# Reworked schedule of weight loads, bias-row traffic, low-part splits and the second norm's sum of squares across SP, PE, ACT, Pool and DVE

A Trainium2 kernel in raw Bass, reviewed for correctness before it was run.

## The reference

~~~python
import math
import jax
import jax.numpy as jnp
from jax import lax
import numpy as np
D_MODEL = 1024
BATCH = 1
SEQ = 256
DEPTH = 1
A_HEADS = 8
A_HEAD_DIM = 64
A_WIDTH = A_HEADS * A_HEAD_DIM
MOBA_BLOCK = 256
MOBA_TOPK = 3
MOBA_Q_CHUNK = 32
REL_BUCKETS = 32
REL_MAX_DIST = 128
B_HEADS = 8
B_HEAD_DIM = 64
B_WIDTH = B_HEADS * B_HEAD_DIM
DECAY_LORA = 64
AAA_LORA = 64
GATE_LORA = 160
GN_EPS = 64e-5
COL_A = 3 * A_WIDTH
COL_B = 3 * B_WIDTH + DECAY_LORA + AAA_LORA + GATE_LORA
COL_G = 2 * D_MODEL
TOTAL_IN = COL_A + COL_B + COL_G
PEER_HEADS = 8
PEER_NKEYS = 128
PEER_EXPERTS = PEER_NKEYS * PEER_NKEYS
PEER_TOPK = 16
PEER_QDIM = 256
PEER_HALF = PEER_QDIM // 2
PEER_CHUNK = 128
RMS_EPS = 1e-6
NEG = -1e30
kernel_name = 'moba_rwkv7_peer_hybrid'
def rmsnorm(x, g):
    xf = x.astype(jnp.float32)
    y = xf * lax.rsqrt(jnp.mean(xf * xf, axis=-1, keepdims=True) + RMS_EPS)
    return (y * g.astype(jnp.float32)).astype(x.dtype)
def rel_bucket(dist):
    n = jnp.maximum(dist, 0)
    max_exact = REL_BUCKETS // 2
    nf = jnp.maximum(n, 1).astype(jnp.float32)
    large = max_exact + (jnp.log(nf / max_exact) / math.log(REL_MAX_DIST / max_exact)
                         * (REL_BUCKETS - max_exact)).astype(jnp.int32)
    large = jnp.minimum(large, REL_BUCKETS - 1)
    return jnp.where(n < max_exact, n, large)
def moba_attention(q, k, v, rel_bias):
    bsz, seq, heads, hd = q.shape
    n_blocks = -(-seq // MOBA_BLOCK)
    seq_pad = n_blocks * MOBA_BLOCK
    padw = ((0, 0), (0, seq_pad - seq), (0, 0), (0, 0))
    qh = jnp.pad(q, padw).transpose(0, 2, 1, 3)
    kh = jnp.pad(k, padw).transpose(0, 2, 1, 3)
    vh = jnp.pad(v, padw).transpose(0, 2, 1, 3)
    kb = kh.reshape(bsz, heads, n_blocks, MOBA_BLOCK, hd)
    vb = vh.reshape(bsz, heads, n_blocks, MOBA_BLOCK, hd)
    kbar = jnp.mean(kb.astype(jnp.float32), axis=3).astype(q.dtype)
    n_sel = min(MOBA_TOPK, n_blocks)
    scale = 1.0 / math.sqrt(hd)
    b_ix = jnp.arange(bsz)[:, None, None, None]
    h_ix = jnp.arange(heads)[None, :, None, None]
    blk_pos = jnp.arange(MOBA_BLOCK)
    def one_chunk(c):
        q0 = c * MOBA_Q_CHUNK
        blk = q0 // MOBA_BLOCK
        qc = lax.dynamic_slice_in_dim(qh, q0, MOBA_Q_CHUNK, axis=2)
        qpos = q0 + jnp.arange(MOBA_Q_CHUNK)
        k_own = lax.dynamic_slice_in_dim(kh, blk * MOBA_BLOCK, MOBA_BLOCK, axis=2)
        v_own = lax.dynamic_slice_in_dim(vh, blk * MOBA_BLOCK, MOBA_BLOCK, axis=2)
        dist_own = qpos[:, None] - (blk * MOBA_BLOCK + blk_pos)[None, :]
        s_own = (jnp.einsum('bhqd,bhkd->bhqk', qc, k_own).astype(jnp.float32) * scale
                 + rel_bias[:, rel_bucket(dist_own)].astype(jnp.float32)[None])
        s_own = jnp.where(dist_own >= 0, s_own, NEG)
        gate = jnp.einsum('bhqd,bhnd->bhqn', qc, kbar).astype(jnp.float32)
        gate = jnp.where(jnp.arange(n_blocks) < blk, gate, -jnp.inf)
        _, sel = lax.top_k(gate, n_sel)
        valid = sel < blk
        k_g = kb[b_ix, h_ix, sel]
        v_g = vb[b_ix, h_ix, sel]
        dist_sel = qpos[:, None, None] - (sel[..., None] * MOBA_BLOCK + blk_pos)
        bias_sel = rel_bias[h_ix[..., None], rel_bucket(dist_sel)].astype(jnp.float32)
        s_sel = jnp.einsum('bhqd,bhqnkd->bhqnk', qc, k_g).astype(jnp.float32) * scale + bias_sel
        s_sel = jnp.where(valid[..., None], s_sel, NEG)
        logits = jnp.concatenate(
            [s_own, s_sel.reshape(bsz, heads, MOBA_Q_CHUNK, n_sel * MOBA_BLOCK)], axis=-1)
        p = jax.nn.softmax(logits, axis=-1).astype(v.dtype)
        p_own = p[..., :MOBA_BLOCK]
        p_sel = p[..., MOBA_BLOCK:].reshape(bsz, heads, MOBA_Q_CHUNK, n_sel, MOBA_BLOCK)
        return (jnp.einsum('bhqk,bhkd->bhqd', p_own, v_own)
                + jnp.einsum('bhqnk,bhqnkd->bhqd', p_sel, v_g))
    out = lax.map(one_chunk, jnp.arange(seq_pad // MOBA_Q_CHUNK))
    out = out.transpose(1, 0, 3, 2, 4).reshape(bsz, seq_pad, heads * hd)
    return out[:, :seq]
def rwkv7_time_mix(pb, w0, w_lora_up, a0, a_lora_up, g_lora_up, k_k, k_a, r_k, lnx_g, lnx_b):
    f32 = jnp.float32
    bsz, seq, _ = pb.shape
    o1 = 3 * B_WIDTH
    r, k, v, xw, xa, xg = jnp.split(
        pb, [B_WIDTH, 2 * B_WIDTH, o1, o1 + DECAY_LORA, o1 + DECAY_LORA + AAA_LORA], axis=-1)
    w = -jax.nn.softplus(-(w0 + jnp.tanh(xw) @ w_lora_up).astype(f32)) - 0.5
    decay = jnp.exp(-jnp.exp(w))
    a = jax.nn.sigmoid((a0 + xa @ a_lora_up).astype(f32))
    g = (jax.nn.sigmoid(xg) @ g_lora_up).astype(f32)
    def heads(t):
        return t.astype(f32).reshape(bsz, seq, B_HEADS, B_HEAD_DIM)
    r, k, v, decay, a = heads(r), heads(k), heads(v), heads(decay), heads(a)
    kk = k * k_k.astype(f32).reshape(B_HEADS, B_HEAD_DIM)
    kk = kk / jnp.maximum(jnp.sqrt(jnp.sum(kk * kk, axis=-1, keepdims=True)), 1e-12)
    k = k * (1.0 + (a - 1.0) * k_a.astype(f32).reshape(B_HEADS, B_HEAD_DIM))
    def step(state, inp):
        r_t, w_t, k_t, v_t, kk_t, a_t = inp
        sk = jnp.einsum('bhij,bhj->bhi', state, kk_t)
        state = (state * w_t[:, :, None, :]
                 - sk[..., None] * (kk_t * a_t)[:, :, None, :]
                 + v_t[..., None] * k_t[:, :, None, :])
        return state, jnp.einsum('bhij,bhj->bhi', state, r_t)
    xs = tuple(jnp.moveaxis(t, 1, 0) for t in (r, decay, k, v, kk, a))
    s0 = jnp.zeros((bsz, B_HEADS, B_HEAD_DIM, B_HEAD_DIM), f32)
    _, o = lax.scan(step, s0, xs)
    o = jnp.moveaxis(o, 0, 1)
    mu = jnp.mean(o, axis=-1, keepdims=True)
    var = jnp.mean(jnp.square(o - mu), axis=-1, keepdims=True)
    o = ((o - mu) * lax.rsqrt(var + GN_EPS)).reshape(bsz, seq, B_WIDTH)
    o = o * lnx_g.astype(f32) + lnx_b.astype(f32)
    bonus = (jnp.sum(r * k * r_k.astype(f32), axis=-1, keepdims=True) * v).reshape(bsz, seq, B_WIDTH)
    return ((o + bonus) * g).astype(pb.dtype)
def hybrid_mixer(xn, w_in, rel_bias, rwkv_mu, w0, w_lora_up, a0, a_lora_up, g_lora_up,
                 k_k, k_a, r_k, lnx_g, lnx_b, w_proj_a, w_proj_b, w_out):
    bsz, seq, _ = xn.shape
    p = xn @ w_in
    pa, pb, pg = jnp.split(p, [COL_A, COL_A + COL_B], axis=-1)
    q, k, v = (t.reshape(bsz, seq, A_HEADS, A_HEAD_DIM) for t in jnp.split(pa, 3, axis=-1))
    o_a = moba_attention(q, k, v, rel_bias)
    pb_prev = jnp.pad(pb, ((0, 0), (1, 0), (0, 0)))[:, :seq]
    pb_mix = pb + rwkv_mu * (pb_prev - pb)
    o_b = rwkv7_time_mix(pb_mix, w0, w_lora_up, a0, a_lora_up, g_lora_up,
                         k_k, k_a, r_k, lnx_g, lnx_b)
    gate_a, gate_b = jnp.split(jax.nn.sigmoid(pg.astype(jnp.float32)), 2, axis=-1)
    y = (gate_a * (o_a @ w_proj_a).astype(jnp.float32)
         + gate_b * (o_b @ w_proj_b).astype(jnp.float32))
    return y.astype(xn.dtype) @ w_out
def peer_ffn(xn, peer_wq, peer_subkeys, peer_u, peer_v):
    f32 = jnp.float32
    bsz, seq, d = xn.shape
    n_tok = bsz * seq
    xt = xn.reshape(n_tok, d)
    q = (xt @ peer_wq).reshape(n_tok, PEER_HEADS, 2, PEER_HALF)
    s = jnp.einsum('thpc,hpnc->thpn', q, peer_subkeys).astype(f32)
    top_s, top_i = lax.top_k(s, PEER_TOPK)
    kk2 = PEER_TOPK * PEER_TOPK
    cand_s = (top_s[:, :, 0, :, None] + top_s[:, :, 1, None, :]).reshape(n_tok, PEER_HEADS, kk2)
    cand_i = (top_i[:, :, 0, :, None] * PEER_NKEYS + top_i[:, :, 1, None, :]).reshape(n_tok, PEER_HEADS, kk2)
    best_s, best_pos = lax.top_k(cand_s, PEER_TOPK)
    idx = jnp.take_along_axis(cand_i, best_pos, axis=-1)
    gates = jax.nn.softmax(best_s, axis=-1)
    n_ch = n_tok // PEER_CHUNK
    xr = xt.reshape(n_ch, PEER_CHUNK, d)
    ir = idx.reshape(n_ch, PEER_CHUNK, PEER_HEADS, PEER_TOPK)
    gr = gates.reshape(n_ch, PEER_CHUNK, PEER_HEADS, PEER_TOPK)
    def one_chunk(args):
        xc, ic, gc = args
        u_g = peer_u[ic]
        h = jax.nn.gelu(jnp.einsum('chkd,cd->chk', u_g, xc).astype(f32), approximate=False) * gc
        v_g = peer_v[ic]
        return jnp.einsum('chk,chkd->cd', h.astype(peer_v.dtype), v_g)
    out = lax.map(one_chunk, (xr, ir, gr))
    return out.reshape(bsz, seq, d).astype(xn.dtype)
def setup_inputs(seed: int = 0) -> dict:
    key = jax.random.key(seed)
    ks = jax.random.split(key, 26)
    f32 = jnp.float32
    L = DEPTH
    def nrm(k, shape, scale):
        return jax.random.normal(k, shape, f32) * scale
    ratio = jnp.arange(B_WIDTH, dtype=f32) / (B_WIDTH - 1)
    return {
        'x': nrm(ks[0], (BATCH, SEQ, D_MODEL), 1.0),
        'norm1_g': 1.0 + nrm(ks[1], (L, D_MODEL), 0.02),
        'w_in': nrm(ks[2], (L, D_MODEL, TOTAL_IN), D_MODEL ** -0.5),
        'rwkv_mu': jax.random.uniform(ks[3], (L, COL_B), f32),
        'w0': (-6.5 + 5.0 * ratio ** 0.85)[None, :] + nrm(ks[4], (L, B_WIDTH), 0.1),
        'w_lora_up': nrm(ks[5], (L, DECAY_LORA, B_WIDTH), 0.1),
        'a0': nrm(ks[6], (L, B_WIDTH), 0.1),
        'a_lora_up': nrm(ks[7], (L, AAA_LORA, B_WIDTH), AAA_LORA ** -0.5),
        'g_lora_up': nrm(ks[8], (L, GATE_LORA, B_WIDTH), GATE_LORA ** -0.5),
        'k_k': 0.85 + nrm(ks[9], (L, B_WIDTH), 0.05),
        'k_a': 1.0 + nrm(ks[10], (L, B_WIDTH), 0.05),
        'r_k': nrm(ks[11], (L, B_HEADS, B_HEAD_DIM), 0.1),
        'lnx_g': 1.0 + nrm(ks[12], (L, B_WIDTH), 0.02),
        'lnx_b': nrm(ks[13], (L, B_WIDTH), 0.02),
        'w_proj_a': nrm(ks[14], (L, A_WIDTH, D_MODEL), A_WIDTH ** -0.5),
        'w_proj_b': nrm(ks[15], (L, B_WIDTH, D_MODEL), B_WIDTH ** -0.5),
        'w_out': nrm(ks[16], (L, D_MODEL, D_MODEL), D_MODEL ** -0.5),
        'norm2_g': 1.0 + nrm(ks[17], (L, D_MODEL), 0.02),
        'peer_wq': nrm(ks[18], (L, D_MODEL, PEER_HEADS * PEER_QDIM), D_MODEL ** -0.5),
        'peer_subkeys': nrm(ks[19], (L, PEER_HEADS, 2, PEER_NKEYS, PEER_HALF), PEER_HALF ** -0.5),
        'peer_u': nrm(ks[20], (L, PEER_EXPERTS, D_MODEL), D_MODEL ** -0.5),
        'peer_v': nrm(ks[21], (L, PEER_EXPERTS, D_MODEL), 0.5),
        'rel_bias': nrm(ks[22], (A_HEADS, REL_BUCKETS), 0.5),
        'normf_g': 1.0 + nrm(ks[23], (D_MODEL,), 0.02),
    }
def reference(x, norm1_g, w_in, rwkv_mu, w0, w_lora_up, a0, a_lora_up, g_lora_up, k_k, k_a,
              r_k, lnx_g, lnx_b, w_proj_a, w_proj_b, w_out, norm2_g, peer_wq, peer_subkeys,
              peer_u, peer_v, rel_bias, normf_g):
    h = x
    for l in range(DEPTH):
        xn = rmsnorm(h, norm1_g[l])
        h = h + hybrid_mixer(xn, w_in[l], rel_bias, rwkv_mu[l], w0[l], w_lora_up[l], a0[l],
                             a_lora_up[l], g_lora_up[l], k_k[l], k_a[l], r_k[l], lnx_g[l],
                             lnx_b[l], w_proj_a[l], w_proj_b[l], w_out[l])
        xn = rmsnorm(h, norm2_g[l])
        h = h + peer_ffn(xn, peer_wq[l], peer_subkeys[l], peer_u[l], peer_v[l])
    return rmsnorm(h, normf_g)
_drawn_inputs = setup_inputs
def setup_inputs(seed=0):
    import zlib
    import numpy as np
    out = dict(_drawn_inputs(seed))
    spreads = {}
    factors = {'lnx_g': 2.976, 'lnx_b': 2.873, 'normf_g': 2.902}
    for name, (base, spread) in spreads.items():
        noise = np.random.default_rng([zlib.crc32(name.encode()), seed]).standard_normal(out[name].shape)
        drawn = base * np.exp(spread * noise) if base else spread * noise
        out[name] = jnp.asarray(drawn.astype(out[name].dtype))
    for name, factor in factors.items():
        out[name] = (out[name] * factor).astype(out[name].dtype)
    return out
~~~

## The kernel before

This version passed the check below.

Parts that the change does not touch are left out, as marked.

~~~python
import math
from contextlib import ExitStack
import concourse.bass as bass
from concourse import mybir
F32 = mybir.dt.float32
F32R = mybir.dt.float32r
BF16 = mybir.dt.bfloat16
U32 = mybir.dt.uint32
ALU = mybir.AluOpType
ACT = mybir.ActivationFunctionType
AX_X = mybir.AxisListType.X
P = 128
T = 256
NT = T // P
D = 1024
KT = D // P
HEADS = 8
HD = 64
W = HEADS * HD
CT = W // P
LORA = 64
GLORA = 160
NB_R = 16
NB_IN = 28
NB_GATE = 16
NKEYS = 128
TOPK = 16
RMS_EPS = 1e-6
GN_EPS = 64e-5
NEG = -1e30
LOWEST = -3.0e38
RAW = 4
HALF = NKEYS // 2
PICKS_AT = 12
V_N1, V_N2 = 0, 8
V_W0, V_A0, V_KK, V_KA, V_RK, V_LG, V_LB = 16, 20, 24, 28, 32, 36, 40
V_MU = 44
NMIX = 15
NVEC = V_MU + NMIX
C_ID, C_ONE, C_BLK, C_IOTA, C_M4, C_NM1, C_NM1T, C_LV = 0, 128, 256, 384, 512, 1024, 1152, 1280
LEVELS = [2, 4, 8, 16, 32, 64]
NCONST = C_LV + 128 * len(LEVELS)
def block_program(nc, x, w_in, w_proj, w_out, w_q, u_t, v_t, vecs, gain_row, lora_wa, lora_g, rel_bias_t, bucket_onehot,
                  consts, subkeys_t, out):
    with ExitStack() as ctx:
        def sb(name, shape, dt=F32):
            return ctx.enter_context(nc.sbuf_tensor(name, shape, dt))
        def sem(name):
            return ctx.enter_context(nc.semaphore(name))
# ... lines 50 to 69 left out
        PS = ctx.enter_context(nc.psum_tensor("PS", [P, 8, 512], F32))
        bias_dram = nc.dram_tensor("bias_rows", [HEADS, P, 512], F32, kind="Internal").ap()
# ... lines 72 to 109 left out
        KR = area(R0 + 2048, 2048, CT, 2, T)
# ... lines 111 to 114 left out
        E = area(R0 + 12288, CT * 2 * 129, CT, 2, 129)
# ... lines 116 to 119 left out
        X = area(R0 + 16384, 2048, 16, P)
        XT = area(R0 + 18432, 2048, 16, P)
# ... lines 122 to 124 left out
        ST = area(R0 + 24064, 256, CT, HD)
# ... lines 126 to 130 left out
        S = area(22528, 4096, 2, 16, P)
# ... lines 132 to 180 left out
        o_ps, o_sb, mu_ps, cen_sb, var_ps, ob_made = (sem("o_ps"), sem("o_sb"), sem("mu_ps"), sem("cen_sb"),
                                                      sem("var_ps"), sem("ob_made"))
        y_made, h_made = sem("y_made"), sem("h_made")
        subk_in, score_ps, score_sb = sem("subk_in"), sem("score_ps"), sem("score_sb")
        shift_made, exp_made, picks_made, picks_ps, picks_sb = (sem("shift_made"), sem("exp_made"), sem("picks_made"),
# ... lines 186 to 194 left out
        U_IN, U_PROJ, U_OUT, U_Q, U_U, U_V = 0, 44, 52, 60, 76, 204
        block = ctx.enter_context(nc.Block())
        @block.sync
        def _(sp):
            def load(src, j):
                sp.dma_start(raw[:, j, :], src).then_inc(landed[j], 16)
            sp.dma_start(con[:, 0:C_M4], consts[:, 0:C_M4]).then_inc(const_in, 16)
            for n in range(NT):
                sp.dma_start(xin[:, n, :], x[P * n:P * n + P, :]).then_inc(x_in, 16)
            sp.dma_start(vec[:], vecs).then_inc(const_in, 16)
            for j in range(RAW):
                load(w_in[j], j)
            sp.dma_start(con[:, C_M4:NCONST], consts[:, C_M4:NCONST]).then_inc(mask_in, 16)
            sp.wait_ge(dve_step, REL_ROW)
            for dst, src in ((bonehot[0:33], bucket_onehot), (relb[0:32, 0:8], rel_bias_t), (lwa, lora_wa),
                             (lg0, lora_g[0:P]), (lg1[0:GLORA - P], lora_g[P:GLORA])):
                sp.dma_start(dst, src).then_inc(lora_in, 16)
            for j in range(RAW):
                sp.wait_ge(unit_done, j + 1)
                load(w_in[RAW + j], j)
            sp.wait_ge(rows_sb, 1)
            sp.dma_start(bias_dram, rowsb[0:HEADS, :].unsqueeze(1).to_broadcast([HEADS, P, 512])
                         ).then_inc(rows_out, 16)
            for j in range(RAW):
                sp.wait_ge(unit_done, RAW + j + 1)
                load(w_in[2 * RAW + j], j)
            sp.wait_ge(rows_out, 16)
            for qt, c0, nk in ((0, 0, P), (1, P, T)):
                src = bass.AP(bias_dram.tensor, T - 1 - qt * P, [[511, P], [512 * P, HEADS], [1, nk]])
                sp.dma_start(Sb[:, :, c0:c0 + nk], src).then_inc(bias_in, 16)
            with sp.Fori(3, U_PROJ // 4) as i:
                for j in range(RAW):
                    sp.wait_ge(unit_done, 4 * i + (j - 3))
                    load(w_in[4 * i + j], j)
            for g in range(U_PROJ, U_OUT):
                sp.wait_ge(unit_done, g - 3)
                load(w_proj[g - U_PROJ], g % 4)
            for g in range(U_OUT, U_Q):
                sp.wait_ge(unit_done, g - 3)
                load(w_out[g - U_OUT], g % 4)
            for j in range(RAW):
                sp.wait_ge(unit_done, U_Q + j - 3)
                load(w_q[j], j)
            sp.wait_ge(h_made, 8)
            sp.dma_start(subk, subkeys_t).then_inc(subk_in, 16)
            with sp.Fori(1, 4) as i:
                for j in range(RAW):
                    sp.wait_ge(unit_done, 4 * i + (U_Q + j - 3))
                    load(w_q[4 * i + j], j)
            for j in range(RAW):
                sp.wait_ge(unit_done, U_U + j - 3)
                load(u_t[j], j)
            with sp.Fori(1, 32) as i:
                for j in range(RAW):
                    sp.wait_ge(unit_done, 4 * i + (U_U + j - 3))
                    load(u_t[4 * i + j], j)
            for j in range(RAW):
                sp.wait_ge(unit_done, U_V + j - 3)
                load(v_t[j], j)
            sp.wait_ge(coef_made, HALF + 2)
            sp.dma_start(gain_all, gain_row.to_broadcast([P, D])).then_inc(gain_in, 16)
            with sp.Fori(1, 32) as i:
                for j in range(RAW):
                    sp.wait_ge(unit_done, 4 * i + (U_V + j - 3))
                    load(v_t[4 * i + j], j)
            for n in range(4):
# ... lines 261 to 265 left out
        def _(pe):
            mm = nc.tensor.matmul
            def splits_ready(g, lo_sem, lo_count):
                pe.wait_ge(hi_made, g + 1)
                pe.wait_ge(lo_sem, lo_count)
            def product(ps, s, mh, ml, k0=0, k1=KT, tile_ready=None):
                for k in range(k0, k1):
                    if tile_ready:
# ... lines 274 to 285 left out
            def low_part_made(n):
                def wait(k):
                    if k < XL_POOL:
                        pe.wait_ge(xl_pool, XL_POOL * n + k + 1)
                    else:
                        pe.wait_ge(xl_dve, (KT - XL_POOL) * n + k - XL_POOL + 1)
                return wait
            pe.sem_inc(act_evac, 2)
            pe.sem_inc(hot_ps, 2)
# ... lines 295 to 305 left out
            def first_unit(i, j, tile_ready=None):
                splits_ready(4 * i + j, lo_dve, 4 * i + (j + 1))
                pe.wait_ge(act_evac, 4 * i + (j + 1))
                product(PS[:, j % 2, 0:T], j, xh, xl, tile_ready=tile_ready).then_inc(unit_done, 1)
            for j in range(4):
                first_unit(0, j, None if j else low_part_made(0))
# ... lines 312 to 314 left out
            def in_unit(i, j):
                splits_ready(4 * i + j, lo_pool, 4 * i + (j + 1 - NB_R))
                pe.wait_ge(act_evac, 4 * i + (j + 1))
                product(PS[:, j % 2, 0:T], j, xh, xl).then_inc(unit_done, 1)
            def units(*gs):
                for g in gs:
                    in_unit(g // 4, g % 4)
            units(16, 17, 18, 19, 20, 21)
            pe.wait_ge(lor_act, 3)
            pe.wait_ge(rows_sb, 1)
            for c in range(CT):
                col = slice(P * c, P * c + P)
# ... lines 327 to 334 left out
            units(22, 23, 24, 25, 26, 27)
            def head_sums(bank, src):
                for n in range(NT):
                    for c in range(CT):
# ... lines 339 to 352 left out
            head_sums(2, tmp).then_inc(kk_ss, 1)
            pe.wait_ge(act_evac, 2 + NB_IN)
            for n in range(NT):
                for c in range(CT):
# ... lines 357 to 376 left out
            pe.wait_ge(rkv_made, 2)
            pe.wait_ge(sc_sb, HEADS)
            for bank, src, n in ((6, vB, 0), (7, vB, 1), (2, kh, 0), (3, bh, 0)):
                for c in range(CT):
# ... lines 381 to 400 left out
            pe.wait_ge(p_made, 2)
            pe.wait_ge(act_evac, 2 + NB_IN + 4)
            for h in range(HEADS):
                if h >= 4:
# ... lines 405 to 407 left out
                last.then_inc(pt_ps, 1)
            pe.wait_ge(pt_sb, 2 * HEADS)
            for h in range(HEADS):
                b, c = HD * (h % 2), h // 2
# ... lines 412 to 493 left out
            pe.wait_ge(gn_wide, 1)
            spread_heads(5, osb_flat).then_inc(gn_ps, 1)
            units(43)
            evacs = U_PROJ
            pe.wait_ge(act_evac, 2 + evacs)
            for g in range(U_PROJ, U_OUT):
                splits_ready(g, lo_pool, g + 1 - NB_R)
                if g >= U_PROJ + 2:
                    pe.wait_ge(dve_evac, g - U_PROJ - 1)
                product(PS[:, g % 2, 0:T], g % 4, oh, ol, 0, 4)
                pe.wait_ge(ob_made, 1)
                product(PS[:, g % 2, T:2 * T], g % 4, oh, ol, 4, 8).then_inc(unit_done, 1)
            for g in range(U_OUT, U_Q):
                splits_ready(g, lo_dve, g - 35)
                if g >= U_OUT + 2:
                    pe.wait_ge(h_made, g - U_OUT - 1)
                product(PS[:, g % 2, 0:T], g % 4, xh, xl,
                        tile_ready=(lambda k: pe.wait_ge(y_made, k + 1)) if g == U_OUT else None
                        ).then_inc(unit_done, 1)
            for k in range(KT):
                pe.wait_ge(sq_made, k + 1)
                for t in range(NT):
                    last = mm(PS[:, 2 + t, 0:1], sq[:, k, P * t:P * t + P], ones[:, 0:1], start=(k == 0),
                              stop=(k == KT - 1))
            last.then_inc(ss_made, 1)
            spread_rms(1)
            def query_unit(i, j, tile_ready=None):
                splits_ready(4 * i + (U_Q + j), lo_dve, 4 * i + (U_Q + j - 35))
                pe.wait_ge(act_evac, 4 * i + (U_PROJ + j + 1))
                product(PS[:, j % 2, 0:T], j, xh, xl, tile_ready=tile_ready).then_inc(unit_done, 1)
            for j in range(4):
                query_unit(0, j, None if j else low_part_made(1))
            with pe.Fori(1, 4) as i:
                for j in range(4):
                    query_unit(i, j)
            evacs += 16
            pe.wait_ge(act_evac, evacs + 2)
            pe.wait_ge(subk_in, 16)
            for m in range(8):
                n, q = m // 4, m % 4
                if m >= 4:
                    pe.wait_ge(score_sb, m - 3)
                for u in range(4 * q, 4 * q + 4):
                    last = mm(PS[:, 4 + m % 4, P * (u % 4):P * (u % 4) + P], qT[:, u, P * n:P * n + P], subk[:, u, :],
                              start=True, stop=True)
                last.then_inc(score_ps, 1)
            def expert_unit(i, j):
                splits_ready(4 * i + (U_U + j), lo_pool, 4 * i + (U_OUT - NB_R + j + 1))
                pe.wait_ge(act_evac, 4 * i + (evacs + j + 1))
                product(PS[:, j % 2, 0:T], j, xh, xl).then_inc(unit_done, 1)
            with pe.Fori(0, PICKS_AT + 1) as i:
                for j in range(4):
                    expert_unit(i, j)
            pe.wait_ge(picks_made, 1)
            pe.wait_ge(score_sb, 8)
            for b, src in ((2, i1s), (3, i2s), (4, bvs)):
                for n in range(NT):
                    last = nc.tensor.transpose(PS[:, b, P * n:P * n + P], src[:, n, :], ident)
                last.then_inc(picks_ps, 1)
            with pe.Fori(PICKS_AT + 1, HALF // 4) as i:
                for j in range(4):
                    expert_unit(i, j)
            pe.wait_ge(picks_sb, 3)
            with pe.Fori(HALF // 4, NKEYS // 4) as i:
                for j in range(4):
                    expert_unit(i, j)
# ... lines 560 to 566 left out
            evacs += NKEYS
            pe.wait_ge(act_evac, evacs + 2)
            pe.wait_ge(gates_used, HALF + 2)
            pe.wait_ge(zero_made, 1)
            for b in range(4):
                mm(PS[:, b, :], zeros[:, 0:P], zeros, start=True, stop=False, skip_group_check=True)
                for k in range(4 * (b % 2), 4 * (b % 2) + 4):
                    c = P * (k % 4)
                    mm(PS[:, b, c:c + P], xT[:, k, P * (b // 2):P * (b // 2) + P], ident, start=False, stop=False,
                       skip_group_check=True)
            with pe.Fori(0, NKEYS // 4) as i:
                for j in range(4):
                    splits_ready(4 * i + (U_V + j), lo_dve, 4 * i + (U_U + j - 35))
                    pe.wait_ge(gh_made, 4 * i + (j + 1))
                    pe.wait_ge(gl_made, 4 * i + (j + 1))
                    for b in range(4):
                        o = PS[:, b, :]
                        t = slice(P * (b // 2), P * (b // 2) + P)
                        c = slice(512 * (b % 2), 512 * (b % 2) + 512)
                        mm(o, gh[:, j, t], hi[:, j, c], start=False, stop=False, skip_group_check=True)
                        mm(o, gl[:, j, t], hi[:, j, c], start=False, stop=False, skip_group_check=True)
                        last = mm(o, gh[:, j, t], lo[:, j, c], start=False, stop=False, skip_group_check=True)
                    last.then_inc(unit_done, 1)
            for b in range(4):
                mm(PS[:, b, :], zeros[:, 0:P], zeros, start=False, stop=True,
                   skip_group_check=True).then_inc(acc_done, 1)
        @block.scalar
        def _(act):
            def make_hi(G, j):
                act.wait_ge(landed[j], 16 * G + 16)
                nc.scalar.copy(hi[:, j, :], raw[:, j, :]).then_inc(hi_made, 1)
            def next_hi(G, j):
                make_hi(G if j < 2 else G + 1, (j + 2) % 4)
            def rms_root(n):
                act.wait_ge(inv_made, n + 1)
                nc.scalar.activation(rms[:, 0:2], rms[:, 0:2], ACT.Sqrt).then_inc(root_made, 1)
            def operand_high(n):
                for k in range(KT):
                    act.wait_ge(scaled, KT * n + k + 1)
                    nc.scalar.copy(xh[:, k, :], xn[:, k, :]).then_inc(xh_made, 1)
            act.wait_ge(x_in, 32)
            for n in range(NT):
                nc.scalar.activation(sq.rearrange("p a b -> p (a b)")[:, D * n:D * n + D], xin[:, n, :], ACT.Square,
                                     accum_out=rms[:, n:n + 1]).then_inc(ss_made, 1)
            rms_root(0)
            make_hi(0, 0)
            make_hi(0, 1)
            operand_high(0)
            act.wait_ge(rows_ps, 1)
            nc.scalar.copy(rowsb[0:HEADS, :], PS[0:HEADS, 3, :]).then_inc(rows_sb, 1)
            def in_evac(i, j):
                next_hi(i, j)
                act.wait_ge(unit_done, 4 * i + (j + 1))
                nc.scalar.copy(pT[:, 4 * i + j, :], PS[:, j % 2, 0:T]).then_inc(act_evac, 1)
            def gate_evac(*gs):
                for g in gs:
                    next_hi(g // 4, g % 4)
                    act.wait_ge(unit_done, g + 1)
                    nc.scalar.activation(gates[:, (g - NB_IN - 4) % NB_GATE, :], PS[:, g % 2, 0:T],
                                         ACT.Sigmoid).then_inc(act_evac, 1)
            with act.Fori(0, NB_R // 4 + 1) as i:
                for j in range(4):
                    in_evac(i, j)
# ... lines 630 to 633 left out
            for j in range(2):
                in_evac(NB_R // 4 + 1, j)
            for c in range(CT):
                b = 2 + 3 * (c % 2)
# ... lines 638 to 645 left out
            act.wait_ge(kk_ss, 1)
            nc.scalar.activation(kk_scale, PS[:, 2, 0:16], ACT.Sqrt).then_inc(kk_root, 1)
            act.wait_ge(mid_made, 1)
            for c in range(CT):
# ... lines 650 to 655 left out
            nc.scalar.activation(small[:, 48:52], small[:, 52:56], ACT.Exp).then_inc(e_made, 1)
            for n in range(NT):
                act.wait_ge(vA_ps, n + 1)
                nc.scalar.copy(vtokA[:, n, :], PS[:, 4 + n, :]).then_inc(vA_sb, 1)
# ... lines 660 to 663 left out
            act.wait_ge(sc_max, 2)
            for h in range(HEADS):
                for n, a, b in ((0, 0, P), (1, P, P + T)):
                    nc.scalar.activation(Sb[:, h, a:b], Sb[:, h, a:b], ACT.Exp, bias=small[:, 8 * n + h:8 * n + h + 1],
                                         accum_out=small[:, 16 + 8 * n + h:17 + 8 * n + h]).then_inc(sc_exp, 1)
            for h in range(HEADS):
                act.wait_ge(pt_ps, h + 1)
                nc.scalar.copy(PT01[:, h, :], PS[:, h % 4, 0:T]).then_inc(pt_sb, 1)
                nc.scalar.copy(PT2[:, h, :], PS[:, h % 4, T:T + P]).then_inc(pt_sb, 1)
            gate_evac(32, 33, 34)
            for n in range(4 * (len(LEVELS) - 1)):
                act.wait_ge(flip_ps, n + 1)
                q = n % 4
                nc.scalar.copy(XT[:, 4 * q:4 * q + 4, :].rearrange("p a b -> p (a b)"), PS[:, q, :]).then_inc(flip_sb, 1)
            gate_evac(*range(35, 42))
            act.wait_ge(gn_inv, 1)
            nc.scalar.activation(gn_scale, gn_scale, ACT.Sqrt).then_inc(gn_root, 1)
            gate_evac(42, 43)
            for g in range(U_PROJ, U_Q):
                next_hi(g // 4, g % 4)
                if g >= U_OUT:
                    act.wait_ge(h_made, g - U_OUT + 1)
                    nc.scalar.activation(sq[:, g - U_OUT, :], xT[:, g - U_OUT, :], ACT.Square).then_inc(sq_made, 1)
            rms_root(1)
            operand_high(1)
            with act.Fori(0, 4) as i:
                for j in range(4):
                    next_hi(i + U_Q // 4, j)
                    act.wait_ge(unit_done, 4 * i + (U_Q + j + 1))
                    nc.scalar.copy(qT[:, 4 * i + j, :], PS[:, j % 2, 0:T]).then_inc(act_evac, 1)
            for m in range(8):
                act.wait_ge(score_ps, m + 1)
                nc.scalar.copy(S[:, m // 4, 4 * (m % 4):4 * (m % 4) + 4, :].rearrange("p a b -> p (a b)"),
                               PS[:, 4 + m % 4, :]).then_inc(score_sb, 1)
            nc.scalar.preload_act_table(ACT.Gelu)
            with act.Fori(0, PICKS_AT) as i:
                for j in range(4):
                    next_hi(i + U_U // 4, j)
                    act.wait_ge(unit_done, 4 * i + (U_U + j + 1))
                    nc.scalar.activation(coef[:, 4 * i + j, :], PS[:, j % 2, 0:T], ACT.Gelu).then_inc(act_evac, 1)
            act.wait_ge(shift_made, 2)
            nc.scalar.activation(bvs, bvs, ACT.Exp).then_inc(exp_made, 1)
            nc.scalar.preload_act_table(ACT.Gelu)
            with act.Fori(PICKS_AT, HALF // 4) as i:
                for j in range(4):
                    next_hi(i + U_U // 4, j)
                    act.wait_ge(unit_done, 4 * i + (U_U + j + 1))
                    nc.scalar.activation(coef[:, 4 * i + j, :], PS[:, j % 2, 0:T], ACT.Gelu).then_inc(act_evac, 1)
            with act.Fori(HALF // 4, NKEYS // 4) as i:
                for j in range(4):
                    next_hi(i + U_U // 4, j)
                    act.wait_ge(unit_done, 4 * i + (U_U + j + 1))
                    act.wait_ge(coef_made, 4 * i + (j + 1 - HALF))
                    nc.scalar.activation(gt[:, j % 2, :], PS[:, j % 2, 0:T], ACT.Gelu).then_inc(act_evac, 1)
            def make_gh(i, j):
                act.wait_ge(unit_done, 4 * i + (U_V + j - 3))
                nc.scalar.copy(gh[:, j % 4, :], coef[:, 4 * i + j, :]).then_inc(gh_made, 1)
            act.wait_ge(coef_made, HALF + 2)
# ... lines 722 to 730 left out
            for b in range(4):
# ... lines 732 to 734 left out
                if b >= 2:
                    act.wait_ge(fin_inv, b - 1)
                    n = b - 2
                    nc.scalar.activation(rms[:, 2 * n:2 * n + 1], rms[:, 2 * n:2 * n + 1], ACT.Sqrt
                                         ).then_inc(fin_root, 1)
        @block.gpsimd
        def _(pool):
            def make_lo(i, j):
                pool.wait_ge(hi_made, 4 * i + (j + 1))
                nc.gpsimd.tensor_tensor(lo[:, j, :], raw[:, j, :], hi[:, j, :].bitcast(F32),
                                        ALU.subtract).then_inc(lo_pool, 1)
            def operand_low(n):
                for k in range(XL_POOL):
                    pool.wait_ge(xh_made, KT * n + k + 1)
                    nc.gpsimd.tensor_tensor(xl[:, k, :], xn[:, k, :], xh[:, k, :].bitcast(F32),
                                            ALU.subtract).then_inc(xl_pool, 1)
            operand_low(0)
            with pool.Fori(NB_R // 4, NB_IN // 4 + 1) as i:
                for j in range(4):
                    make_lo(i, j)
            pool.wait_ge(mask_in, 16)
            for q in range(2):
                pool.wait_ge(mat_sb, 4 * q + 4)
                nc.gpsimd.tensor_tensor(XT[:, 4 * q:4 * q + 4, :], mats[:, 4 * q:4 * q + 4, 2, :], bcast4(C_NM1T),
                                        ALU.mult).then_inc(xt_masked, 1)
                pool.wait_ge(xt_masked, q + 1)
                nc.gpsimd.tensor_tensor(XT[:, 4 * q:4 * q + 4, :], XT[:, 4 * q:4 * q + 4, :], bcast4(C_ID),
                                        ALU.add).then_inc(xt_made, 1)
            with pool.Fori(NB_IN // 4 + 1, U_OUT // 4) as i:
                for j in range(4):
                    make_lo(i, j)
            operand_low(1)
            with pool.Fori(0, NKEYS // 4) as i:
                for j in range(4):
                    make_lo(i + U_U // 4, j)
        @block.vector
        def _(dve):
            steps = [0]
            def link(ins):
                steps[0] += 1
                ins.then_inc(dve_step, 1)
                dve.wait_ge(dve_step, steps[0])
            V = nc.vector
            def make_lo(g, j):
                dve.wait_ge(hi_made, g)
                V.tensor_tensor(lo[:, j, :], raw[:, j, :], hi[:, j, :].bitcast(F32),
                                ALU.subtract).then_inc(lo_dve, 1)
            def per_channel(a):
                return vec[:, a:a + 1]
            def rms_inverse(dst, src, inv):
                link(V.tensor_scalar(dst, src, 1.0 / D, RMS_EPS, ALU.mult, ALU.add))
                V.reciprocal(dst, dst).then_inc(inv, 1)
            def rms_scale(n, gain):
                dve.wait_ge(rms_ps, n + 1)
                for k in range(KT):
                    V.scalar_tensor_tensor(out=xn[:, k, :], in0=xT[:, k, :], scalar=per_channel(gain + k),
                                           in1=PS[:, 2, 0:T], op0=ALU.mult, op1=ALU.mult).then_inc(scaled, 1)
                for k in range(XL_POOL, KT):
                    dve.wait_ge(xh_made, KT * n + k + 1)
                    V.tensor_tensor(xl[:, k, :], xn[:, k, :], xh[:, k, :].bitcast(F32), ALU.subtract).then_inc(xl_dve, 1)
            V.memset(relb[0:64, :], NEG).then_inc(dve_step, 1)
            steps[0] += 1
            for b in range(4):
                dve.wait_ge(xt_ps, b + 1)
                V.tensor_copy(xT[:, 2 * b:2 * b + 2, :], PS[:, 4 + b, :].rearrange("p (a b) -> p a b", a=2)
                              ).then_inc(xt_sb, 1)
            dve.wait_ge(ss_made, NT)
            rms_inverse(rms[:, 0:2], rms[:, 0:2], inv_made)
            dve.wait_ge(xt_sb, 4)
            rms_scale(0, V_N1)
            with dve.Fori(0, NB_R // 4) as i:
                for j in range(4):
                    make_lo(4 * i + (j + 1), j)
            dve.wait_ge(act_evac, 2 + NB_R)
            m15 = pT[:, 0:NMIX, :]
            V.tensor_tensor(mix[:, :, 1:T], m15[:, :, 0:T - 1], m15[:, :, 1:T], ALU.subtract)
            link(V.tensor_scalar(mix[:, :, 0:1], m15[:, :, 0:1], -1.0, None, ALU.mult))
            for c in range(NMIX):
                last = V.scalar_tensor_tensor(out=mix[:, c, :], in0=mix[:, c, :], scalar=per_channel(V_MU + c),
                                              in1=m15[:, c, :], op0=ALU.mult, op1=ALU.add)
            last.then_inc(mix_made, 1)
            def split_out(dst0, src):
                link(V.tensor_copy(oh[:, dst0[0]:dst0[1], :], src))
                return V.tensor_tensor(ol[:, dst0[0]:dst0[1], :], src, oh[:, dst0[0]:dst0[1], :].bitcast(F32),
                                       ALU.subtract)
            dve.wait_ge(mix_made, 1)
            dve.wait_ge(rows_sb, 1)
            for c in range(CT):
                last = V.tensor_scalar(kk[:, c, :], kB[:, c, :], per_channel(V_KK + c), None, ALU.mult)
# ... lines 824 to 835 left out
            V.tensor_scalar(sm, mids, -1.0, None, ALU.mult)
            V.tensor_tensor(small[:, 52:56].unsqueeze(2), mids[:, :, 1:2], mids[:, :, 0:1], ALU.subtract)
            V.tensor_copy(small[:, 40:48].rearrange("p (c n) -> p c n", n=2), mids).then_inc(mid_made, 1)
            dve.wait_ge(kk_root, 1)
            link(V.tensor_scalar(kk_scale, kk_scale, 1e-12, None, ALU.max))
            link(V.reciprocal(kk_scale, kk_scale))
            V.tensor_copy(tmp_flat.rearrange("p (a b) -> p a b", b=HD),
                          kk_scale.unsqueeze(2).to_broadcast([P, 16, HD])).then_inc(kk_inv, 1)
            for c in range(CT):
                last = V.tensor_scalar(k2[:, c, :], aB[:, c, :], 1.0, per_channel(V_KA + c), ALU.subtract, ALU.mult)
            link(last)
            link(V.scalar_tensor_tensor(out=k2, in0=k2, scalar=1.0, in1=kB, op0=ALU.add, op1=ALU.mult))
            dve.wait_ge(kk_ps, 1)
            for b in range(2):
                last = V.tensor_tensor(kk[:, 2 * b:2 * b + 2, :], kk[:, 2 * b:2 * b + 2, :],
                                       PS[:, 2 + b, :].rearrange("p (a b) -> p a b", a=2), ALU.mult)
            last.then_inc(kk_used, 1)
            dve.wait_ge(kk_used, 1)
            link(V.tensor_tensor(aB, kk, aB, ALU.mult))
            for c in range(CT):
                last = V.scalar_tensor_tensor(out=lw[:, c, :], in0=rB[:, c, :], scalar=per_channel(V_RK + c),
                                              in1=k2[:, c, :], op0=ALU.mult, op1=ALU.mult)
            last.then_inc(rkv_made, 1)
            dve.wait_ge(bias_in, 32)
            for h in range(HEADS):
                dve.wait_ge(sc_ps, h + 1)
                V.scalar_tensor_tensor(out=Sb[:, h, :], in0=PS[:, S_BANKS[h % 4], 0:384], scalar=HD ** -0.5,
                                       in1=Sb[:, h, :], op0=ALU.mult, op1=ALU.add).then_inc(sc_sb, 1)
            dve.wait_ge(sc_sb, HEADS)
            V.tensor_reduce(small[:, 0:8], Sb[:, :, 0:P], AX_X, ALU.max, negate=True).then_inc(sc_max, 1)
            V.tensor_reduce(small[:, 8:16], Sb[:, :, P:P + T], AX_X, ALU.max, negate=True).then_inc(sc_max, 1)
            dve.wait_ge(vA_sb, 2)
            dve.wait_ge(e_made, 4 * CT + 1)
            V.tensor_tensor(bh, aB, EI, ALU.mult)
            V.tensor_tensor(kh, k2, EI, ALU.mult)
            for n in range(NT):
                t = slice(P * n, P * n + P)
                V.tensor_tensor(KR[:, :, 0, t], kk[:, :, t], E[:, :, n, 0:P], ALU.mult)
# ... lines 874 to 883 left out
            for m in range(16):
                dve.wait_ge(mat_ps, m + 1)
                V.tensor_tensor(mats[:, m, :, :].rearrange("p a b -> p (a b)"), PS[:, 4 + m % 4, :], mask4,
                                ALU.mult).then_inc(mat_sb, 1)
            id4 = ident.unsqueeze(1).to_broadcast([P, 4, P])
            def bank4(b):
                return PS[:, b, :].rearrange("p (a b) -> p a b", a=4)
# ... lines 891 to 894 left out
            V.tensor_tensor(Sb[:, :, P:P + T], Sb[:, :, P:P + T],
                            small[:, 24:32].unsqueeze(2).to_broadcast([P, HEADS, T]), ALU.mult).then_inc(p_made, 1)
            for q in range(4):
                dve.wait_ge(m1_ps, q + 1)
# ... lines 899 to 923 left out
            for n in range(NT):
# ... lines 925 to 928 left out
                if n == 0:
                    dve.wait_ge(st_ps, 1)
                    V.tensor_tensor(ST, PS[:, 5, 0:CT * HD].rearrange("p (c i) -> p c i", i=HD),
                                    small[:, 48:52].unsqueeze(2).to_broadcast([P, CT, HD]), ALU.mult).then_inc(st_sb, 1)
            dve.wait_ge(x_sb, 4 * len(LEVELS))
            dve.wait_ge(o_ps, 1)
# ... lines 935 to 950 left out
            V.tensor_copy(osb_flat.rearrange("p (a b) -> p a b", b=HD),
                          gn_scale.unsqueeze(2).to_broadcast([P, 16, HD])).then_inc(gn_wide, 1)
            dve.wait_ge(gn_ps, 1)
            for b in range(2):
# ... lines 955 to 959 left out
            ya, yb = xn[:, 0, :], xn[:, 1, :]
            dve.wait_ge(act_evac, 2 + U_PROJ)
            for g in range(U_PROJ, U_OUT):
                k = g - U_PROJ
                dve.wait_ge(unit_done, g + 1)
                V.tensor_tensor(ya, PS[:, g % 2, 0:T], gates[:, k, :], ALU.mult)
                last = V.tensor_tensor(yb, PS[:, g % 2, T:2 * T], gates[:, KT + k, :], ALU.mult)
                last.then_inc(dve_evac, 1)
                dve.wait_ge(dve_evac, k + 1)
                link(V.tensor_tensor(ya, ya, yb, ALU.add))
                link(V.tensor_copy(xh[:, k, :], ya))
                V.tensor_tensor(xl[:, k, :], ya, xh[:, k, :].bitcast(F32), ALU.subtract).then_inc(y_made, 1)
                dve.wait_ge(y_made, k + 1)
            make_lo(U_OUT + 1, 0)
            make_lo(U_OUT + 2, 1)
            for g in range(U_OUT, U_Q):
                if g < U_Q - 2:
                    make_lo(g + 3, (g + 2) % 4)
                k = g - U_OUT
                dve.wait_ge(unit_done, g + 1)
                V.tensor_tensor(xT[:, k, :], xT[:, k, :], PS[:, g % 2, 0:T], ALU.add).then_inc(h_made, 1)
            dve.wait_ge(h_made, 8)
            dve.wait_ge(ss_made, NT + 1)
            rms_inverse(rms[:, 0:2].unsqueeze(2), PS[:, 2:4, 0:1], inv_made)
            rms_scale(1, V_N2)
            with dve.Fori(0, 4) as i:
                for j in range(4):
                    make_lo(4 * i + (U_Q + j + 1), j)
            for n in range(NT):
                dve.wait_ge(score_sb, 8)
                def top16(values, vals, idx):
                    N = len(values)
                    for u in range(N):
                        last = V.max(vals[u][:, 0:8], values[u])
                    link(last)
                    for u in range(N):
                        last = V.max_index(idx[u][:, 0:8], vals[u][:, 0:8], values[u])
                    link(last)
# ... lines 998 to 1011 left out
                cand4 = cand.rearrange("p h (a b) -> p h a b", a=TOPK)
                link(V.tensor_tensor(cand4, tv4[:, :, 0, :].unsqueeze(3).to_broadcast([P, HEADS, TOPK, TOPK]),
                                     tv4[:, :, 1, :].unsqueeze(2).to_broadcast([P, HEADS, TOPK, TOPK]), ALU.add))
                top16([cand[:, h, :] for h in range(HEADS)], [bvs[:, n, 16 * h:16 * h + 16] for h in range(HEADS)],
# ... lines 1016 to 1028 left out
                b3 = bvs[:, n, :].rearrange("p (h k) -> p h k", k=TOPK)
                V.tensor_copy(small[:, 0:8].unsqueeze(2), b3[:, :, 0:1]).then_inc(dve_step, 1)
                steps[0] += 1
                dve.wait_ge(dve_step, steps[0])
# ... lines 1033 to 1053 left out
            def coefficients(i, j):
# ... lines 1055 to 1058 left out
                V.tensor_tensor(c, PS[:, 2 + j % 2, :].rearrange("p (t k) -> p k t", t=4), c,
                                ALU.mult).then_inc(gates_used, 1)
                dve.wait_ge(act_evac, n + (2 + U_PROJ + 16 + HALF + 1))
                dve.wait_ge(gates_used, n + 3)
                c = coef[:, n + HALF, :]
# ... lines 1064 to 1066 left out
            one_hots(0, 1)
            dve.wait_ge(act_evac, 2 + U_PROJ + 16 + HALF)
            with dve.Fori(0, T // 16 - 1) as i:
                for j in range(4):
# ... lines 1071 to 1096 left out
XL_POOL = 5
S_BANKS = [6, 7, 2, 3]
REL_ROW = 1
# ... lines 1100 to 1130 left out
def kernel(**inputs):
# ... lines 1132 to 1173 left out
    for name, a in arrays.items():
        a = _np.ascontiguousarray(a)
        sent[f"in_{name}"] = a
        args.append(nc.dram_tensor(f"in_{name}", a.shape, _mybir.dt.from_np(a.dtype), kind="ExternalInput").ap())
    args.append(nc.dram_tensor("out_0", (T, D), F32, kind="ExternalOutput").ap())
# ... lines 1179 to 1182 left out
~~~

## The change

The change shortens waits at several places in a hand-synchronised five-engine block. Bias-row DMAs are cut into per-head and per-half pieces and interleaved with the weight loads. The first weight split and the Sqrt table load move ahead of the first norm. Pool takes over the low parts of the first four output-projection units, so that unit `U_OUT` can start on each `y` tile as it is made. The squares for the second norm move from ACT to DVE, and PE sums them between output-projection units.

~~~diff
--- before.py
+++ after.py
@@ -208,22 +208,26 @@
             sp.wait_ge(dve_step, REL_ROW)
             for dst, src in ((bonehot[0:33], bucket_onehot), (relb[0:32, 0:8], rel_bias_t), (lwa, lora_wa),
                              (lg0, lora_g[0:P]), (lg1[0:GLORA - P], lora_g[P:GLORA])):
                 sp.dma_start(dst, src).then_inc(lora_in, 16)
-            for j in range(RAW):
-                sp.wait_ge(unit_done, j + 1)
-                load(w_in[RAW + j], j)
-            sp.wait_ge(rows_sb, 1)
-            sp.dma_start(bias_dram, rowsb[0:HEADS, :].unsqueeze(1).to_broadcast([HEADS, P, 512])
-                         ).then_inc(rows_out, 16)
-            for j in range(RAW):
-                sp.wait_ge(unit_done, RAW + j + 1)
-                load(w_in[2 * RAW + j], j)
-            sp.wait_ge(rows_out, 16)
-            for qt, c0, nk in ((0, 0, P), (1, P, T)):
-                src = bass.AP(bias_dram.tensor, T - 1 - qt * P, [[511, P], [512 * P, HEADS], [1, nk]])
-                sp.dma_start(Sb[:, :, c0:c0 + nk], src).then_inc(bias_in, 16)
-            with sp.Fori(3, U_PROJ // 4) as i:
+            for g in range(RAW, 5 * RAW):
+                sp.wait_ge(unit_done, g - 3)
+                load(w_in[g], g % 4)
+                h = g - 5
+                if h == 0:
+                    sp.wait_ge(rows_sb, 1)
+                if 0 <= h < HEADS:
+                    sp.dma_start(bias_dram[h:h + 1], rowsb[h:h + 1, :].unsqueeze(1).to_broadcast([1, P, 512])
+                                 ).then_inc(rows_out, 16)
+                q = g - 14
+                if q == 0:
+                    sp.wait_ge(rows_out, 16 * HEADS)
+                if 0 <= q < 4:
+                    h0, qt = 4 * (q // 2), q % 2
+                    src = bass.AP(bias_dram.tensor, 512 * P * h0 + T - 1 - qt * P, [[511, P], [512 * P, 4],
+                                                                                   [1, P + P * qt]])
+                    sp.dma_start(Sb[:, h0:h0 + 4, P * qt:P * qt + P + P * qt], src).then_inc(bias_in, 16)
+            with sp.Fori(5, U_PROJ // 4) as i:
                 for j in range(RAW):
                     sp.wait_ge(unit_done, 4 * i + (j - 3))
                     load(w_in[4 * i + j], j)
             for g in range(U_PROJ, U_OUT):
@@ -502,24 +506,28 @@
                     pe.wait_ge(dve_evac, g - U_PROJ - 1)
                 product(PS[:, g % 2, 0:T], g % 4, oh, ol, 0, 4)
                 pe.wait_ge(ob_made, 1)
                 product(PS[:, g % 2, T:2 * T], g % 4, oh, ol, 4, 8).then_inc(unit_done, 1)
+            def sum_squares(k):
+                pe.wait_ge(sq_made, k + 1)
+                for t in range(NT):
+                    last = mm(PS[:, 2 + t, 0:1], sq[:, k, P * t:P * t + P], ones[:, 0:1], start=(k == 0),
+                              stop=(k == KT - 1))
+                return last
             for g in range(U_OUT, U_Q):
-                splits_ready(g, lo_dve, g - 35)
+                splits_ready(g, *((lo_pool, g + 1 - NB_R) if g < U_OUT + 4 else (lo_dve, g - 39)))
                 if g >= U_OUT + 2:
                     pe.wait_ge(h_made, g - U_OUT - 1)
                 product(PS[:, g % 2, 0:T], g % 4, xh, xl,
                         tile_ready=(lambda k: pe.wait_ge(y_made, k + 1)) if g == U_OUT else None
                         ).then_inc(unit_done, 1)
-            for k in range(KT):
-                pe.wait_ge(sq_made, k + 1)
-                for t in range(NT):
-                    last = mm(PS[:, 2 + t, 0:1], sq[:, k, P * t:P * t + P], ones[:, 0:1], start=(k == 0),
-                              stop=(k == KT - 1))
-            last.then_inc(ss_made, 1)
+                if g >= U_OUT + 2:
+                    sum_squares(g - U_OUT - 2)
+            sum_squares(KT - 2)
+            sum_squares(KT - 1).then_inc(ss_made, 1)
             spread_rms(1)
             def query_unit(i, j, tile_ready=None):
-                splits_ready(4 * i + (U_Q + j), lo_dve, 4 * i + (U_Q + j - 35))
+                splits_ready(4 * i + (U_Q + j), lo_dve, 4 * i + (U_Q + j - 39))
                 pe.wait_ge(act_evac, 4 * i + (U_PROJ + j + 1))
                 product(PS[:, j % 2, 0:T], j, xh, xl, tile_ready=tile_ready).then_inc(unit_done, 1)
             for j in range(4):
                 query_unit(0, j, None if j else low_part_made(1))
@@ -537,9 +545,9 @@
                     last = mm(PS[:, 4 + m % 4, P * (u % 4):P * (u % 4) + P], qT[:, u, P * n:P * n + P], subk[:, u, :],
                               start=True, stop=True)
                 last.then_inc(score_ps, 1)
             def expert_unit(i, j):
-                splits_ready(4 * i + (U_U + j), lo_pool, 4 * i + (U_OUT - NB_R + j + 1))
+                splits_ready(4 * i + (U_U + j), lo_pool, 4 * i + (U_OUT + 4 - NB_R + j + 1))
                 pe.wait_ge(act_evac, 4 * i + (evacs + j + 1))
                 product(PS[:, j % 2, 0:T], j, xh, xl).then_inc(unit_done, 1)
             with pe.Fori(0, PICKS_AT + 1) as i:
                 for j in range(4):
@@ -575,9 +583,9 @@
                     mm(PS[:, b, c:c + P], xT[:, k, P * (b // 2):P * (b // 2) + P], ident, start=False, stop=False,
                        skip_group_check=True)
             with pe.Fori(0, NKEYS // 4) as i:
                 for j in range(4):
-                    splits_ready(4 * i + (U_V + j), lo_dve, 4 * i + (U_U + j - 35))
+                    splits_ready(4 * i + (U_V + j), lo_dve, 4 * i + (U_U + j - 39))
                     pe.wait_ge(gh_made, 4 * i + (j + 1))
                     pe.wait_ge(gl_made, 4 * i + (j + 1))
                     for b in range(4):
                         o = PS[:, b, :]
@@ -607,12 +615,13 @@
             act.wait_ge(x_in, 32)
             for n in range(NT):
                 nc.scalar.activation(sq.rearrange("p a b -> p (a b)")[:, D * n:D * n + D], xin[:, n, :], ACT.Square,
                                      accum_out=rms[:, n:n + 1]).then_inc(ss_made, 1)
+            make_hi(0, 0)
+            nc.scalar.preload_act_table(ACT.Sqrt)
             rms_root(0)
-            make_hi(0, 0)
+            operand_high(0)
             make_hi(0, 1)
-            operand_high(0)
             act.wait_ge(rows_ps, 1)
             nc.scalar.copy(rowsb[0:HEADS, :], PS[0:HEADS, 3, :]).then_inc(rows_sb, 1)
             def in_evac(i, j):
                 next_hi(i, j)
@@ -680,11 +689,9 @@
             nc.scalar.activation(gn_scale, gn_scale, ACT.Sqrt).then_inc(gn_root, 1)
             gate_evac(42, 43)
             for g in range(U_PROJ, U_Q):
                 next_hi(g // 4, g % 4)
-                if g >= U_OUT:
-                    act.wait_ge(h_made, g - U_OUT + 1)
-                    nc.scalar.activation(sq[:, g - U_OUT, :], xT[:, g - U_OUT, :], ACT.Square).then_inc(sq_made, 1)
+            nc.scalar.preload_act_table(ACT.Sqrt)
             rms_root(1)
             operand_high(1)
             with act.Fori(0, 4) as i:
                 for j in range(4):
@@ -759,9 +766,9 @@
                                         ALU.mult).then_inc(xt_masked, 1)
                 pool.wait_ge(xt_masked, q + 1)
                 nc.gpsimd.tensor_tensor(XT[:, 4 * q:4 * q + 4, :], XT[:, 4 * q:4 * q + 4, :], bcast4(C_ID),
                                         ALU.add).then_inc(xt_made, 1)
-            with pool.Fori(NB_IN // 4 + 1, U_OUT // 4) as i:
+            with pool.Fori(NB_IN // 4 + 1, U_OUT // 4 + 1) as i:
                 for j in range(4):
                     make_lo(i, j)
             operand_low(1)
             with pool.Fori(0, NKEYS // 4) as i:
@@ -799,11 +806,14 @@
                 V.tensor_copy(xT[:, 2 * b:2 * b + 2, :], PS[:, 4 + b, :].rearrange("p (a b) -> p a b", a=2)
                               ).then_inc(xt_sb, 1)
             dve.wait_ge(ss_made, NT)
             rms_inverse(rms[:, 0:2], rms[:, 0:2], inv_made)
+            make_lo(1, 0)
             dve.wait_ge(xt_sb, 4)
             rms_scale(0, V_N1)
-            with dve.Fori(0, NB_R // 4) as i:
+            for j in range(1, 4):
+                make_lo(j + 1, j)
+            with dve.Fori(1, NB_R // 4) as i:
                 for j in range(4):
                     make_lo(4 * i + (j + 1), j)
             dve.wait_ge(act_evac, 2 + NB_R)
             m15 = pT[:, 0:NMIX, :]
@@ -855,9 +865,9 @@
             for c in range(CT):
                 last = V.scalar_tensor_tensor(out=lw[:, c, :], in0=rB[:, c, :], scalar=per_channel(V_RK + c),
                                               in1=k2[:, c, :], op0=ALU.mult, op1=ALU.mult)
             last.then_inc(rkv_made, 1)
-            dve.wait_ge(bias_in, 32)
+            dve.wait_ge(bias_in, 64)
             for h in range(HEADS):
                 dve.wait_ge(sc_ps, h + 1)
                 V.scalar_tensor_tensor(out=Sb[:, h, :], in0=PS[:, S_BANKS[h % 4], 0:384], scalar=HD ** -0.5,
                                        in1=Sb[:, h, :], op0=ALU.mult, op1=ALU.add).then_inc(sc_sb, 1)
@@ -969,21 +979,22 @@
                 link(V.tensor_tensor(ya, ya, yb, ALU.add))
                 link(V.tensor_copy(xh[:, k, :], ya))
                 V.tensor_tensor(xl[:, k, :], ya, xh[:, k, :].bitcast(F32), ALU.subtract).then_inc(y_made, 1)
                 dve.wait_ge(y_made, k + 1)
-            make_lo(U_OUT + 1, 0)
-            make_lo(U_OUT + 2, 1)
             for g in range(U_OUT, U_Q):
-                if g < U_Q - 2:
+                if g >= U_OUT + 2:
                     make_lo(g + 3, (g + 2) % 4)
                 k = g - U_OUT
                 dve.wait_ge(unit_done, g + 1)
                 V.tensor_tensor(xT[:, k, :], xT[:, k, :], PS[:, g % 2, 0:T], ALU.add).then_inc(h_made, 1)
-            dve.wait_ge(h_made, 8)
+                dve.wait_ge(h_made, k + 1)
+                V.tensor_tensor(sq[:, k, :], xT[:, k, :], xT[:, k, :], ALU.mult).then_inc(sq_made, 1)
             dve.wait_ge(ss_made, NT + 1)
             rms_inverse(rms[:, 0:2].unsqueeze(2), PS[:, 2:4, 0:1], inv_made)
             rms_scale(1, V_N2)
-            with dve.Fori(0, 4) as i:
+            for j in (2, 3):
+                make_lo(U_Q + j + 1, j)
+            with dve.Fori(1, 4) as i:
                 for j in range(4):
                     make_lo(4 * i + (U_Q + j + 1), j)
             for n in range(NT):
                 dve.wait_ge(score_sb, 8)
~~~

## The check

The check is the build for the chip, then a run in the instruction-level simulator with its race detector on. The run must end, and the outputs must be finite and agree with the reference within bounds. The ways it can end:

A. it passes
B. a data race: two accesses to the same memory (SBUF, PSUM or DRAM) that nothing orders, a PSUM bank conflict among them
C. a semaphore race: a wait that different increments can meet, or an increment or clear that is not ordered with a wait and can change what the wait sees
D. deadlock or hang: instructions wait on each other for ever, whether the build finds the cycle, the simulator stops, or the run times out
E. NaN or inf turns up in an output or on the way
F. wrong values: finite, but they differ from the reference by more than the check allows
G. a read of memory that was never written or still holds another tile's data, or an access out of bounds
H. the build refuses the kernel: no space, an operand or instruction that the hardware rules do not allow, or a check of the builder such as low-precision accumulation
I. the chip stops the program with an error

## The review, before the run

**Counts**
- Pool: `Fori(NB_IN // 4 + 1, U_OUT // 4 + 1)` covers units 32..55, so `lo_pool` reaches 40. Unit g waits for g+1-16, and the expert units start at 41. These agree.
- DVE: units 0..15 give 16. Units 56..61 come from the loop for g = 54..59, then 62 and 63, then 64..75, for 36 in all. `g - 39` gives 17 at unit 56, query unit 60 waits for 21 and V unit 204 waits for 37. All match.
- `rows_out` totals 8×16 = 128 and `bias_in` 4×16 = 64; both waits ask for the full total.
- `ss_made` still reaches NT+1. `sum_squares` runs k = 0..5 inside the loop, then 6 and 7.

**SP**
- Loads 4..19 each wait for `unit_done` ≥ g-3, and the loop resumes at i = 5, g = 20. No unit is skipped or repeated.
- The `Sb` slices are 0:128 and 128:384, matching nk = 128 and 256. The added offset `512 * P * h0` is the head stride.
- The `rows_sb` wait at g = 5 needs nothing that SP issues later.
- Loads from g = 15 on follow the `rows_out` wait, so the `mix` writes are still ordered after the reads of `rowsb`.

**Start-up**
- ACT now does `make_hi(0, 0)` before `rms_root(0)`, and DVE does `make_lo(1, 0)` before `rms_scale`; there is no cycle.
- Unit 0 still waits per tile through `low_part_made(0)`.
- Only a hidden alias of `hi` with `xin` could hurt; nothing shown suggests one.

**Sum of squares**
- DVE waits `h_made` ≥ k+1 before squaring, and PE waits `sq_made`.
- The accumulations sit in banks 2 and 3 and the units in banks 0 and 1, so the open groups do not share a zero region.
- Query units 60 and 61 reuse banks 0 and 1 after `sq_made` ≥ 8, which implies all eight evacuations.

**Hand-over of banks 0 and 1 from projection to output units (least trust)**
- Unit 50 puts both halves of its result in bank 0. DVE reads them at k = 6 with `V.tensor_tensor(ya, PS[:, g % 2, 0:T], ...)` and the `yb` line, then raises `dve_evac` to 7.
- Unit 52 writes `PS[:, 0, 0:T]`, so it must follow `dve_evac` ≥ 7 or `y_made` ≥ 7.
- PE's last wait on `dve_evac` is at unit 51: g-U_PROJ-1 = 6, which covers unit 49 only.
- The `h_made` guard starts at `g >= U_OUT + 2`, so units 52 and 53 have no bank guard of their own.
- In the old version `splits_ready(52, lo_dve, 17)` supplied the order. DVE made that low part after the whole `y` loop, whose last act is to wait for `y_made` ≥ 8.
- Unit 52 now waits for `lo_pool` ≥ 37. Pool's `make_lo` for unit 52 waits only for `hi_made` ≥ 53. ACT's hi copy waits only for `landed[0]`, and SP's load only for `unit_done` ≥ 49. None of these passes through DVE's evacuation of unit 50.
- What remains is `tile_ready`: tile k waits `y_made` ≥ k+1. Tile 0 needs `y_made` ≥ 1, and tiles 0..5 reach at most 6. Only tiles 6 and 7 are ordered after the reads of unit 50.
- Six tiles of matmuls into bank 0, the first with a start flag, are therefore unordered with DVE's reads of the same addresses.
- Unit 53 is safe, because unit 52's tile 7 waits `y_made` ≥ 8.
- The Trainium skill's "PSUM — Partial Sum Buffer" page says a TensorE write and a VectorE read on one bank and quadrant at once are a collision that the hardware does not arbitrate.
- In practice DVE may finish reading unit 50 while PE runs unit 51, so the values may come out right. No semaphore guarantees it, and a race detector looks for that order.
- `pe.wait_ge(dve_evac, 7)` before unit 52 would close the gap.

No deadlock turned up: ACT runs ahead to unit 61 limited only by `landed`, and each DVE `make_lo` needs a load released by a unit already done. Operand shapes and dtypes are like those already accepted.

Chances: A 12, B 78, C 3, D 2, E 1, F 2, G 1, H 1, I 0.

Forecast: B.

## The result

The version failed with a data race.

~~~text
PsumBankConflict: PSUM bank conflict (core 0): PE WRITE(PS) and the earlier DVE READ(PS) both use PSUM bank 0, partitions 0-31, and nothing orders them: the earlier instruction is DVE instruction #241 and engine PE is only synchronized with DVE instructions through #236. Two engines may not access one 2048-byte PSUM bank within the same 32-partition quadrant at the same time, reads included and whether or not their bytes overlap (here partitions 0-127 on DVE and 0-127 on PE): the bank is one single-ported RAM per partition and the hardware does not arbitrate. On trn2 the NEFF runs to completion and NRT reports TRAINIUM_NC_ERROR_TYPE_PSUM_COLLISION (NRT_EXEC_COMPLETED_WITH_ERR, code 1004), a colliding read can return corrupted data and a colliding Activation or DVE write is mostly dropped; measured for every pairing of a PE write, an Activation read or write and a DVE read or write in one block, clean across quadrants and across banks. Order the two with a semaphore wait, or put them on different banks. (neuron-cc's scheduler fences such pairs, in a pass concourse does not run; Tile serializes the accesses to each PSUM bank.)
Prior Instruction I-4769 : DVE TensorTensor out=[dt.float32@arena_set+23808:[[32768, 128], [1, 256]]] in=[dt.float32@PS_set+256:[[4096, 128], [1, 256]], dt.float32@arena_set+3584:[[32768, 128], [1, 256]]] op=AluOpType.mult  update:S[dve_evacuated]++1
Current Instruction I-2299 :  PE Matmult wait:S[y_made]>=1 out=[dt.float32@PS_set:[[4096, 128], [1, 256]]] in=[dt.float32r@xh_set:[[2048, 128], [1, 256]], dt.float32r@hi_set:[[4096, 128], [1, 128]]] start_tensor_calc=True stop_tensor_calc=False tile_size=(128, 128) tile_position=(0, 0) 
~~~

## The repair

A later version passed the same check. Against the failing version:

~~~diff
--- before.py
+++ after.py
@@ -511,18 +511,20 @@
                 pe.wait_ge(sq_made, k + 1)
                 for t in range(NT):
                     last = mm(PS[:, 2 + t, 0:1], sq[:, k, P * t:P * t + P], ones[:, 0:1], start=(k == 0),
                               stop=(k == KT - 1))
                 return last
             for g in range(U_OUT, U_Q):
                 splits_ready(g, *((lo_pool, g + 1 - NB_R) if g < U_OUT + 4 else (lo_dve, g - 39)))
                 if g >= U_OUT + 2:
                     pe.wait_ge(h_made, g - U_OUT - 1)
+                else:
+                    pe.wait_ge(dve_evac, g - U_PROJ - 1)
                 product(PS[:, g % 2, 0:T], g % 4, xh, xl,
                         tile_ready=(lambda k: pe.wait_ge(y_made, k + 1)) if g == U_OUT else None
                         ).then_inc(unit_done, 1)
                 if g >= U_OUT + 2:
                     sum_squares(g - U_OUT - 2)
             sum_squares(KT - 2)
             sum_squares(KT - 1).then_inc(ss_made, 1)
             spread_rms(1)
             def query_unit(i, j, tile_ready=None):
~~~

## Why

**The fault.** The change removed the only wait that ordered the writes of unit 52's first six tiles to PSUM bank 0 after DVE's reads of unit 50 from that bank. The lines involved are in the PE loop over `range(U_OUT, U_Q)`:

- `splits_ready(g, *((lo_pool, g + 1 - NB_R) if g < U_OUT + 4 else (lo_dve, g - 39)))`
- `if g >= U_OUT + 2:` in front of `pe.wait_ge(h_made, g - U_OUT - 1)`

**Who uses bank 0.** Projection units 44 to 51 put both halves of their result in bank `g % 2`. DVE reads the halves into `ya` and `yb`, and the `yb` instruction raises `dve_evac`. Unit 50 is k = 6, so `dve_evac` reaches 7 only once bank 0 has been read for the last time in that loop. Unit 52 writes `PS[:, 0, 0:T]` next.

**What PE has waited for by then.** PE's last wait on `dve_evac` is at unit 51. There `g - U_PROJ - 1` is 6, which covers k = 5 (unit 49, bank 1). The `h_made` guard starts at unit 54. `lo_pool` is raised by Pool after ACT's hi copy, and that copy's own wait is only for the load. The load waits for `unit_done`, which PE itself raises. None of these runs through DVE's reads of unit 50.

**What the old version had.** `splits_ready(g, lo_dve, g - 35)` asked for 17 at unit 52. DVE made its 17th low part with `make_lo(U_OUT + 1, 0)`, which stood after the `y` loop and its final `dve.wait_ge(y_made, k + 1)`. A wait meant for the weight split thus also covered the bank. Moving that split to Pool took the cover away.

**How the message fits.** The PE instruction waits `S[y_made]>=1`, has `start_tensor_calc=True` and writes 256 columns at the start of `PS`. That is the first tile of unit 52. The DVE instruction reads `PS_set+256` and raises `dve_evacuated`, so it is a `yb` read of bank 0.

DVE issues five compute instructions per projection unit: `ya`, `yb`, the add, the copy and the subtract. If the numbering counts only these, #236 is the `yb` of k = 5 and #241 the `yb` of k = 6. That matches a PE synchronised through `dve_evac` 6. The numbering is inferred.

**The repair.** The added branch `else: pe.wait_ge(dve_evac, g - U_PROJ - 1)` gives 7 at unit 52 and 8 at unit 53. The first is the missing order, and it is a real cure: PE cannot start unit 52 on bank 0 until DVE's last read of unit 50 has completed. The wait for 8 is redundant, because unit 52's tile 7 already waits for `y_made` ≥ 8.

No cycle arises, since PE has issued units 50 and 51 before either wait. The repair touches no other line, and the repaired version passed. So the bias-row DMAs, the start-up order, the squares on DVE and the shifted `lo_dve` and `lo_pool` counts did not need to change.

**Not settled.** The run stopped at the conflict, so nothing shows whether the output values would have been right. What the extra wait costs in time is not shown.

## On a chip

It can do harm: the Trainium skill's "PSUM — Partial Sum Buffer" page reports measured collisions between TensorE writes and VectorE reads of one bank and quadrant, disjoint columns included, with status 1004 and wrong read data. Whether the two accesses would overlap in time on a chip is not shown; unit 51's matmuls stand between unit 50 and unit 52.

## The review in hindsight

The review was right in both the letter and the place. The deciding step was to ask what the replaced wait had guaranteed beyond its name: "In the old version `splits_ready(52, lo_dve, 17)` supplied the order."

It put numbers on the remaining waits. `dve_evac` reached only 6 at unit 51, the `h_made` guard began at unit 54, and the `lo_pool` chain was followed back through ACT and SP without meeting DVE. It also did not take `tile_ready` for a bank guard: tile 0 needs only `y_made` ≥ 1, which is the wait printed in the tool message. The wait it proposed, `pe.wait_ge(dve_evac, 7)`, is what the repair computes at unit 52.

One safe line cannot be fully weighed from the page. "the `mix` writes are still ordered after the reads of `rowsb`" holds by the waits shown: DVE waits for `act_evac` ≥ 2 + `NB_R`, which needs unit 15, whose load follows the `rows_out` wait. Whether that order matters depends on the two sharing memory, and the lines that place those areas are left out above. The repaired version passed with that part unchanged.

## What to carry to other kernels

When a producer's work moves to another engine, list everything that a wait on its old semaphore implied through that engine's program order, not only the data it names. A wait on a low part made by DVE also ordered PE after DVE's reads of a PSUM bank, and the same wait on Pool did not. At the seam between two loops that share PSUM banks, compute for the first units of the second loop which semaphore value proves the bank's last read. Waits that release operands tile by tile can leave the output bank unprotected for the first tiles.
